# A change to a kernel

A Trainium2 kernel in raw Bass. Each change is traced through the code before it is run; then its result is given, and at the end why.

## The inputs

From the reference program:

~~~python
D_MODEL = 1024
BATCH = 1
SEQ = 512
DEPTH = 2
DEC_BATCH = 8
DEC_SEQ = 4
PAST_LEN = 4096
PAGE_SIZE = 128
MIX_WIDTH = D_MODEL
H_GLA = 4
DV_GLA = (MIX_WIDTH // 2) // H_GLA
DK_GLA = DV_GLA // 2
GATE_RANK = 16
GATE_TEMP = 16.0
H_RET = 4
DK_RET = (MIX_WIDTH // 2) // H_RET
DV_RET = DK_RET
D_FF = ((8 * D_MODEL // 3 + 127) // 128) * 128
CHUNK = 64
ROPE_BASE = 10000.0
EPS = 1e-6
PROJ_SIZES = (H_GLA * DK_GLA, H_GLA * DK_GLA, H_GLA * DV_GLA, H_GLA * DV_GLA, GATE_RANK,
              H_RET * DK_RET, H_RET * DK_RET, H_RET * DV_RET, H_RET * DV_RET)
PROJ_COLS = sum(PROJ_SIZES)
kernel_name = "hymba_gla_retnet_macaron_step"
_drawn_inputs = setup_inputs
def setup_inputs(seed: int = 0) -> dict:
    key = jax.random.key(seed)
    ks = jax.random.split(key, 16)
    f = jnp.float32
    nrm = lambda k, shape, s: jax.random.normal(k, shape, f) * s
    return {
        "x_prompt": nrm(ks[0], (BATCH, SEQ, D_MODEL), 1.0),
        "x_sample": nrm(ks[1], (DEC_BATCH, DEC_SEQ, D_MODEL), 1.0),
        "state_gla": nrm(ks[2], (DEPTH, DEC_BATCH, H_GLA, DK_GLA, DV_GLA), 2.0),
        "state_ret": nrm(ks[3], (DEPTH, DEC_BATCH, H_RET, DK_RET, DV_RET), 2.0),
        "norm_g": 1.0 + nrm(ks[4], (DEPTH, 6, D_MODEL), 0.05),
        "w1_gu": nrm(ks[5], (DEPTH, D_MODEL, 2 * D_FF), D_MODEL ** -0.5),
        "w1_down": nrm(ks[6], (DEPTH, D_FF, D_MODEL), D_FF ** -0.5),
        "w2_gu": nrm(ks[7], (DEPTH, D_MODEL, 2 * D_FF), D_MODEL ** -0.5),
        "w2_down": nrm(ks[8], (DEPTH, D_FF, D_MODEL), D_FF ** -0.5),
        "w_in": nrm(ks[9], (DEPTH, D_MODEL, PROJ_COLS), D_MODEL ** -0.5),
        "w_a2": nrm(ks[10], (DEPTH, GATE_RANK, H_GLA * DK_GLA), GATE_RANK ** -0.5),
        "b_a": nrm(ks[11], (DEPTH, H_GLA * DK_GLA), 0.1),
        "gn_gla": 1.0 + nrm(ks[12], (DEPTH, H_GLA * DV_GLA), 0.05),
        "gn_ret": 1.0 + nrm(ks[13], (DEPTH, H_RET * DV_RET), 0.05),
        "w_out": nrm(ks[14], (DEPTH, MIX_WIDTH, D_MODEL), MIX_WIDTH ** -0.5),
    }
def setup_inputs(seed=0):
    import zlib
    import numpy as np
    out = dict(_drawn_inputs(seed))
    spreads = {}
    factors = {}
    for name, (base, spread) in spreads.items():
        noise = np.random.default_rng([zlib.crc32(name.encode()), seed]).standard_normal(out[name].shape)
        drawn = base * np.exp(spread * noise) if base else spread * noise
        out[name] = __import__('jax').numpy.asarray(drawn.astype(out[name].dtype))
    for name, factor in factors.items():
        out[name] = (out[name] * factor).astype(out[name].dtype)
    return out
~~~

## The kernel

This version passes the check below. Parts that the changes do not touch are left out, as marked.

~~~python
from contextlib import ExitStack
import concourse.bass as bass
from concourse import mybir
F32 = mybir.dt.float32
F32R = mybir.dt.float32r
U8 = mybir.dt.uint8
ALU = mybir.AluOpType
ACT = mybir.ActivationFunctionType
AX = mybir.AxisListType
P = 128
EPS = 1e-6
LN_EXP = "natural_log_exp_and_others"
# ... lines 13 to 18 left out
PLAIN_GROUPS = 3
TERM_INPUTS = (4, 5, 6, 0, 1, 2, 3)
C_ORDER = ("c11", "u2", "u3", "u4_c22", "c12", "c21")
# ... lines 22 to 34 left out
def trunk_kernel(nc, x_prompt, x_sample, state_gla, state_ret, norm_g, w1_gu, w1_down, w2_gu, w2_down,
# ... lines 36 to 48 left out
    FF = w1_down.shape[1]
    KF = FF // P
# ... lines 51 to 55 left out
    DOWN_KT = [(KF + UNITS - 1 - u) // UNITS for u in range(UNITS)]
# ... lines 57 to 81 left out
    TILE0 = 2 * PLAIN_GROUPS
    NPAIR = KF - TILE0
    TH = T // 2
    KH = KD // 2
    NTERM = len(TERM_INPUTS)
    FIRST_HIGH = 4
    LATE = (NTERM - FIRST_HIGH) * KH
    AWAY0, AWAY1 = KF - LATE, KF - 1
    NAWAY = AWAY1 - AWAY0
    assert NPAIR % 2 == 0 and LATE == 12
# ... lines 92 to 103 left out
    S = NCH
# ... lines 105 to 119 left out
    with ExitStack() as ctx:
# ... lines 121 to 133 left out
        raw = sb("raw", [P, UNITS, UNIT_KT, P])
# ... lines 135 to 164 left out
        h_lo, h_hi = overlay(("h_lo", [P, KF, T], F32R), ("h_hi", [P, KF, T], F32R))
        _, t_2 = overlay(("ahead_of_t_2", [P, (LATE + TILE0) * T], F32), ("t_2", [P, KH, TH], F32))
        _, xn = overlay(("ahead_of_xn", [P, (KF + 9) * T], F32), ("xn", [P, 4, KH, TH], F32))
# ... lines 168 to 198 left out
        sb("h_place", [P, 2 * KF * T])
# ... lines 200 to 251 left out
        gate_scaled, up_scaled = sig("gate_scaled", 2 * TILE0), sig("up_scaled", 2 * TILE0)
        gate_silu, h_prod = sig("gate_silu", 2 * TILE0), sig("h_prod", 2 * TILE0)
        xn_ready, t_ready = sig("xn_ready", 2 * KD), sig("t_ready", 2 * 4)
        xb_high, xb_ready = sig("xb_high", 2 * NTERM), sig("xb_ready", 2 * NTERM)
        pair_loaded = [sem(f"pair_loaded{u}") for u in range(UNITS)]
        sum_ready, term_high, term_done = sig("sum_ready", 2 * NPAIR * 4), sig("term_high", 2 * NPAIR * NTERM), sig("term_done", 2 * NPAIR * NTERM)
        outer_ready, inner_ready = sig("outer_ready", 2 * (3 * NPAIR - 1)), sig("inner_ready", 2 * (4 * NPAIR + 1))
        kept_ready, c_ready = sig("kept_ready", 2 * NPAIR), sig("c_ready", 2 * NPAIR * len(C_ORDER))
        pair_silu, h_made = sig("pair_silu", 2 * NPAIR), sig("h_made", 2 * NPAIR)
        sent_away, fetched = sem("sent_away"), [sem(f"fetched{i}") for i in range(3)]
        hh_ready, h_ready = sig("hh_ready", 2 * KF), sig("h_ready", 2 * KF)
        in_read = sig("in_read", NIN)
        z_ready, z_abs, z_min = sig("z_ready", 1), sig("z_abs", 1), sig("z_min", 1)
        z_exp, z_ln, log_gate, b_ready = sig("z_exp", 1), sig("z_ln", 1), sig("log_gate", 1), sig("b_ready", 1)
        swapped, rot_parts, rotated = sig("swapped", 2 * HR), sig("rot_parts", 2 * HR), sig("rotated", 2 * HR)
        silu_done = sig("silu_done", HA)
        diff_ready, exp_ready, prod_ready = sig("diff_ready", NL + 1), sig("exp_ready", NL + 2), sig("prod_ready", NL + 2)
        diag_prod = sig("diag_prod", 1)
        scores_ready, scores_taken, a_zeroed = sig("scores_ready", NL + 2), sig("scores_taken", NL + 2), sig("a_zeroed", 1)
        NSTEP = NCH + 1
        turned, v_tok_ready, k_tok_ready = sig("turned", NSTEP + 1), sig("v_tok_ready", NCH), sig("k_tok_ready", NCH)
        qd_ready, q_zeroed, q_masked = sig("qd_ready", NCH - 1), sig("q_zeroed", 1), sig("q_masked", 1)
        ret_scores, a_ret_ready = sig("ret_scores", NSTEP), sig("a_ret_ready", NSTEP)
        state_delta, state_ready = sig("state_delta", NCH), sig("state_ready", NCH)
        o_ready, o_sq, o_ms = sig("o_ready", NSTEP), sig("o_sq", NSTEP), sig("o_ms", NSTEP)
        o_log, o_root, o_normed = sig("o_log", NSTEP), sig("o_root", NSTEP), sig("o_normed", NSTEP)
        o_turned, o_gated = sig("o_turned", NSTEP), sig("o_gated", NSTEP - 1)
        first_copied, first_gated = sig("first_copied", 1), sig("first_gated", 1)
        rows_spread = sig("rows_spread", 1)
        k_decayed, k_high, k_low = sig("k_decayed", 1), sig("k_high", 1), sig("k_low", 1)
        v_high, v_low = sig("v_high", 2), sig("v_low", 2)
        v_masked, s_delta, s_updated = sig("v_masked", HA), sig("s_delta", HA), sig("s_updated", HA)
        states_stored, states_loaded = sem("states_stored"), sem("states_loaded")
        oh_ready, ol_ready = sig("oh_ready", 3 * HA), sig("ol_ready", 3 * HA)
        y_turned, y_copied, y_copied_dve = sem("y_turned"), sem("y_copied"), sem("y_copied_dve")
        stored = sem("stored")
        block = ctx.enter_context(nc.Block())
        def out_slot(h):
            return (h % 2, h // 2) if h < HG else ((h - HG) // 2, 2 + (h - HG) % 2)
        CONV = (slice(0, TA), slice(TA, TP), slice(TP, T))
        def head_gain(l, h):
            return vecs[:, bass.ds(l * HG + ((V_GLA if h < HG else V_RET - HG) + h), 1)]
        def wait(eng, signal, l, i):
            eng.wait_ge(signal.sem, signal.at(l, i))
        def split_slot(u, half):
            return 2 * (u % 2) + half
        def half_units(kt):
            return (0, 0, (kt + 1) // 2), (1, (kt + 1) // 2, kt // 2)
        UNIT_ORDER = tuple((u, half) for u in range(UNITS) for half in range(2))
        PAIR_ORDER = ((0, 0), (1, 0), (0, 1), (1, 1)) + UNIT_ORDER[4:]
        def wait_unit(eng, g, u):
            eng.wait_ge(split_used[split_slot(u, 1)], 2 * g + (u // 2 + 2))
        def plain_end(l, f):
            return l * GROUPS + UP[f] + PLAIN_GROUPS
        def wait_pair(eng, l, f, n, u):
            eng.wait_ge(pair_loaded[u], 16 * ((2 * l + f) * (NPAIR // 2) + n // 2 + 1))
        HIGH_ORDER = ((4, 6, 0, 1, 5, 2, 3), (0, 1, 2, 3, 4, 5, 6))
# ... lines 309 to 317 stand in the diff
            wait(eng, term_high, l, (f * NPAIR + n) * NTERM + HIGH_ORDER[n > 0].index(j))
        def wait_done(eng, l, f, n, j):
            wait(eng, term_done, l, (f * NPAIR + n) * NTERM + j)
        def wait_term(eng, l, f, n, j):
            if (n, j) in POOL_LOWS:
                wait(eng, outer_ready, l, f * len(POOL_LOWS) + POOL_LOWS.index((n, j)))
# ... lines 324 to 330 stand in the diff
            if n:
                wait_done(eng, l, f, n - 1, j)
            elif j < SPLIT_SLOTS:
                eng.wait_ge(split_used[j], 2 * plain_end(l, f) + 1)
            elif (l, f) != (0, 0):
                wait_done(eng, l, f - 1, NPAIR - 1, j)
        def term_source(n, j):
            gate, up = 2 * (n % 2), 2 * (n % 2) + 1
            for i, term in SUM_TERM.items():
                if term == j:
                    return sum_place(n, i)
            return {0: raw[:, gate, 0:KH, :], 1: raw[:, gate, KH:KD, :], 6: raw[:, up, KH:KD, :]}[j]
        def low_place(t):
            return h_lo[:, (t + LATE) % KF, :]
        def xb_source(c_):
            return t_2[:, :, :] if c_ == 6 else xn[:, {0: 0, 1: 1, 2: 3, 3: 2, 4: 0, 5: 2}[c_], :, :]
        def wait_away(eng, l, f, t):
            eng.wait_ge(sent_away, 16 * ((2 * l + f) * NAWAY + t - AWAY0 + 1))
        def wait_in_tile(eng, l, t):
            wait_unit(eng, l * GROUPS + (WIN + (t - 1) // UNITS), (t - 1) % UNITS)
        def y_buf(q):
            return y_out if q == 1 else y
        held_ends = [sum(DOWN_KT[:u + 1]) * 2 * P for u in HELD_UNITS]
        needs = [min(n for n, end in enumerate(held_ends) if end >= min((k + 1) * T, held_ends[-1])) for k in range(KD)]
        HELD_PLACE = {k: n for k, n in enumerate(needs) if k == 0 or n != needs[k - 1]}
        STATS_BEHIND = {(l, q): (l, q - 1) if q else (l - 1, 2) for l in range(DEPTH) for q in range(3) if l or q}
        def wait_x(eng, l, q, a, k):
            if l == 0 and q == 0:
                eng.wait_ge(x_ready.sem, a * (KP + 1) + k // 2 + 1)
            else:
                eng.wait_ge(x_ready.sem, X0 + (l * 3 + q - 1) * 2 * KP + a * KP + k // 2 + 1)
        THIRD_OWN, LAST_OWN = {2: w_third}, {2: w_third, 3: w_fourth}
        def weight_place(u, half, k0, n, keep, own=None):
            if own is not None:
                return own[:, k0:k0 + n, 0, :], own[:, k0:k0 + n, 1, :]
            if keep:
                at = sum(DOWN_KT[:u]) + k0
                return held[:, at:at + n, 0, :], held[:, at:at + n, 1, :]
            s = split_slot(u, half)
            return w_hi[:, s, 0:n, :], w_lo[:, s, 0:n, :]
        def ahead_of_wait(eng):
            eng.wait_ge(loaded, LOADS)
        YD = KD // 2
        W = YD * P
        X0 = KD + 1
        STATE_DMAS = (3 + QT + HR) * 16
        STATE_LOADS = (QT + HR) * 16
        LOADS = 5 * 16
        @block.sync
        def _(sp):
            sp.dma_start(cst[:, :], consts[:, 0:TAB0]).then_inc(loaded, 16)
            for c_ in range(NCH // 2):
                sp.dma_start(x_tok[:, c_, :], x_prompt[0, c_ * P:(c_ + 1) * P, :]).then_inc(x_loaded[c_], 16)
            def unit(g, u, rows, kt):
                sp.wait_ge(split_ready[split_slot(u, 1)], 2 * g + (u // 2 + 1))
                sp.sem_inc(units_issued, 1)
                sp.dma_start(raw[:, u, 0:kt, :], rows.rearrange("(k p) m -> p k m", p=P)).then_inc(raw_ready[u], 16)
            def k_parts(g, w, l, cols, kts):
                k0 = 0
                for u in range(UNITS):
                    unit(g, u, w[l, k0 * P:(k0 + kts[u]) * P, cols], kts[u])
                    k0 += kts[u]
            def load_next(l, f, n, e, w_gu, w_down):
                u = 2 * (n % 2) + e
                if n < 2:
                    sp.wait_ge(split_ready[split_slot(u, 1)], 2 * plain_end(l, f) + (u // 2 + 1))
                elif e == 0:
                    wait_sum(sp, l, f, n - 2, 4)
                    wait_term(sp, l, f, n - 2, 1)
                else:
                    wait_term(sp, l, f, n - 2, 6)
                if n < NPAIR:
                    col = (TILE0 + n) * P + e * FF
                    sp.dma_start(raw[:, u, :, :], w_gu[l, :, col:col + P].rearrange("(k p) m -> p k m", p=P))\
                        .then_inc(pair_loaded[u], 16)
                else:
                    k0 = sum(DOWN_KT[:u])
                    sp.dma_start(raw[:, u, 0:DOWN_KT[u], :],
                                 w_down[l, k0 * P:(k0 + DOWN_KT[u]) * P, 0:P].rearrange("(k p) m -> p k m", p=P))\
                        .then_inc(raw_ready[u], 16)
            def send_away(l, f, t):
                wait(sp, h_ready, l, f * KF + t)
                sp.dma_start(h_away[2 * l + f, :, t - AWAY0, :], low_away[:, :].bitcast(F32)).then_inc(sent_away, 16)
            def fetch(l, f, part):
                wait_done(sp, l, f, NPAIR - 1, part)
                t0, t1 = AWAY0 + part * KH, min(AWAY0 + (part + 1) * KH, AWAY1)
                wait_away(sp, l, f, t1 - 1)
                sp.dma_start(h_lo[:, t0 - AWAY0:t1 - AWAY0, :].bitcast(F32), h_away[2 * l + f, :, t0 - AWAY0:t1 - AWAY0, :])\
                    .then_inc(fetched[part], 16)
            def ffn(l, f, w_gu, w_down):
                with sp.Fori(0, PLAIN_GROUPS) as i:
                    for u in range(UNITS):
                        unit(l * GROUPS + UP[f] + i, u, w_gu[l, :, bass.ds(i * (2 * P) + (u // 2 * P + u % 2 * FF), P)], KD)
                for n in range(2):
                    for e in range(2):
                        load_next(l, f, n, e, w_gu, w_down)
                load_next(l, f, 2, 0, w_gu, w_down)
                for n in range(NPAIR):
                    load_next(l, f, n + 2, 1, w_gu, w_down)
                    if AWAY0 <= TILE0 + n - 1 < AWAY1:
                        send_away(l, f, TILE0 + n - 1)
                    if n + 3 < NPAIR + 2:
                        load_next(l, f, n + 3, 0, w_gu, w_down)
                for part in range(3):
                    fetch(l, f, part)
                with sp.Fori(1, DOWN_GROUPS // 2) as m:
                    k_parts(l * GROUPS + DOWN[f] + m, w_down, l, bass.ds(m * P, P), DOWN_KT)
                if f == 0:
                    wait_done(sp, l, f, NPAIR - 1, 6)
                    sp.dma_start(tab[:, :], consts[:, TAB0:]).then_inc(tables_loaded, 16)
                with sp.Fori(DOWN_GROUPS // 2, DOWN_GROUPS) as m:
                    k_parts(l * GROUPS + DOWN[f] + m, w_down, l, bass.ds(m * P, P), DOWN_KT)
            for l in range(DEPTH):
                ffn(l, 0, w1_gu, w1_down)
                for j, (_, col) in enumerate(IN_GROUPS):
                    for u in range(UNITS):
                        unit(l * GROUPS + (WIN + j), u, w_in[l, :, col + u * P:col + (u + 1) * P], KD)
                for j in range(OUT_GROUPS):
                    for u in range(UNITS):
                        unit(l * GROUPS + (WOUT + j), u, w_out[l, :, j * (UNITS * P) + u * P:j * (UNITS * P) + (u + 1) * P], KD)
                    if j == 0:
                        sp.wait_ge(in_read.sem, l * NIN + NIN)
                        for h in range(HR):
                            sp.dma_start(ret_state[:, h, :, :], state_ret[l, :, h].rearrange("b k v -> k b v"))\
                                .then_inc(states_loaded, 16)
                        for q in range(QT):
                            sp.dma_start(gla_state[:, q, :, :], state_gla[l, :, 2 * q:2 * q + 2]
# ... lines 458 to 460 left out
            sp.wait_ge(y_copied, 4)
            sp.dma_start(y_rows[:, 0:2, :], y_tok[:, 0:2, :]).then_inc(stored, 16)
            sp.wait_ge(y_copied, 6)
            sp.dma_start(y_rows[:, 2:4, 0:W], y_tok[:, 2:4, 0:W]).then_inc(stored, 16)
            sp.wait_ge(y_copied_dve, 2)
            sp.dma_start(y_rows[:, 2:4, W:2 * W], y_tok[:, 2:4, W:2 * W]).then_inc(stored, 16)
            sp.wait_ge(y_copied, 7)
            sp.wait_ge(y_copied_dve, 3)
            sp.dma_start(y_sample.rearrange("b t d -> (b t) d"), y_tok[0:TS, NCH, :]).then_inc(stored, 16)
            sp.wait_ge(stored, 4 * 16)
        @block.gpsimd
        def _(pool):
            for s in range(SPLIT_SLOTS):
                pool.sem_inc(split_ready[s], 2)
            pool.wait_ge(loaded, LOADS)
            def group(g, kts, order=UNIT_ORDER, keep=(), own={}):
                for i, (u, half) in enumerate(order):
                    _, k0, n = half_units(kts[u])[half]
                    hi, lo = weight_place(u, half, k0, n, u in keep, own.get(u))
                    pool.wait_ge(hi_split, g * (2 * UNITS) + (i + 1))
                    pool.tensor_tensor(lo, raw[:, u, k0:k0 + n, :], hi.bitcast(F32), ALU.subtract)\
                        .then_inc(split_ready[split_slot(u, half)], 1)
            def spread_sample(l):
                wait(pool, in_read, l, NIN - 1)
                for n, src, dst in ((HA, v_t, v_spread), (HR, k_r, k_spread[:, 0:HR, :]), (QT, k_dec, k_spread[:, HR:HR + QT, :])):
                    o = pool.tensor_copy(dst.rearrange("p h (o t) -> p h o t", o=QUADS),
                                         src[:, :, TP:T].rearrange("p h (o t) -> p h o t", o=1).broadcast_to([P, n, QUADS, TS]))
                o.then_inc(rows_spread.sem, 1)
            def mask_queries(l):
                pool.wait_ge(tables_loaded, 16 * l + 16)
                wait(pool, o_ready, l, NCH - 2)
                pool.sem_inc(mask_begun, 1)
                pool.memset(acc[:, :], 0.0)
                pool.memset(v_tok[:, 0], 0.0).then_inc(q_zeroed.sem, 1)
                wait(pool, q_zeroed, l, 0)
                q_decay = c("q_decay").rearrange("p (h b t) -> p h b t", h=HR, b=1)[:, :, :, 0:DS]
                for n, src, dst in ((QT, q_dec, q_gla_s), (HR, q_r, q_ret_s)):
                    for b0, nb in ((0, NS - 1), (NS - 1, 1)):
                        t0, at, step_ = TP + b0 * DS, b0 * (TS + DS), (TS + DS if nb > 1 else DS)
                        scale = q_decay if n == HR else ones[:, 0:n * DS].rearrange("p (h b t) -> p h b t", h=n, b=1)
                        o = pool.tensor_tensor(
                            dst[:, :, at:at + nb * step_].rearrange("p h (b t) -> p h b t", b=nb)[:, :, :, 0:DS],
                            src[:, :, t0:t0 + nb * DS].rearrange("p h (b t) -> p h b t", b=nb),
                            scale.broadcast_to([P, n, nb, DS]), ALU.mult)
                o.then_inc(q_masked.sem, 1)
            def term_low(l, f, n, j):
                wait_high(pool, l, f, n, j)
                pool.tensor_tensor(term_lo[j], term_source(n, j), term_hi[j].bitcast(F32), ALU.subtract)\
                    .then_inc(outer_ready.sem, 1)
            for l in range(DEPTH):
                for f in range(2):
                    group(l * GROUPS + UP[f], FULL_KT, UNIT_ORDER if l or f else PAIR_ORDER, own=THIRD_OWN)
                    with pool.Fori(1, PLAIN_GROUPS) as i:
                        group(l * GROUPS + UP[f] + i, FULL_KT)
                    for n, j in POOL_LOWS:
                        if j == 6 and n + 1 < NPAIR:
                            wait_sum(pool, l, f, n + 1, 1)
# ... lines 518 to 523 stand in the diff
                        group(l * GROUPS + DOWN[f] + i, DOWN_KT)
                    group(l * GROUPS + DOWN[f] + KD - 1, DOWN_KT, keep=HELD_UNITS)
                    if f == 0:
                        wait(pool, a_high, l, 0)
                        pool.tensor_tensor(a_w[:, :, GR:2 * GR], a_raw[:, :, :], a_w[:, :, 0:GR].bitcast(F32),
                                           ALU.subtract).then_inc(a_split.sem, 1)
                        group(l * GROUPS + WIN, FULL_KT, own=THIRD_OWN)
                        with pool.Fori(1, len(IN_GROUPS)) as i:
                            group(l * GROUPS + WIN + i, FULL_KT)
                        spread_sample(l)
                        mask_queries(l)
                        group(l * GROUPS + WOUT, FULL_KT)
                        group(l * GROUPS + WOUT + 1, FULL_KT, own=LAST_OWN)
        @block.tensor
        def _(pe):
            for s in range(SPLIT_SLOTS):
                pe.sem_inc(split_used[s], 1)
            def wait_split(g, u, half):
                pe.wait_ge(split_ready[split_slot(u, half)], 2 * g + (u // 2 + 3))
            def products(wh, wl, hi, lo, kx, bank, start, stop, parts=(0, 1), turn=0):
                for n, (w, v, k) in enumerate(((wh, hi, kx), (wh, lo, (kx + turn) % KF), (wl, hi, kx))):
                    for a in parts:
                        mm = pe.matmul(bank_part(bank, a), w, v[:, k, TOK[a]], start=(start and n == 0),
                                       stop=(stop and n == 2))
                return mm
            def unit(g, u, kt, hi, lo, k0, bank, first, last, before_k=None, halves=(0, 1), turn=0):
                for half, h0, n in half_units(kt):
                    if half not in halves:
                        continue
                    s = split_slot(u, half)
                    wait_split(g, u, half)
                    for k in range(n):
                        if before_k:
                            before_k(k0 + h0 + k)
                        mm = products(w_hi[:, s, k, :], w_lo[:, s, k, :], hi, lo, k0 + h0 + k, bank, first and h0 + k == 0,
                                      last and h0 + k == kt - 1, turn=turn)
                    mm.then_inc(split_used[s], 1)
            def keep_clock_up(n, bank):
                for _ in range(n):
                    pe.matmul(ps[:, bank, 0:2 * P], ones, cst[:, 0:2 * P], start=True, stop=True)
            def pre_stats(l, q):
                wait(pe, xsq_step, l, q * KP + KP - 1)
                for cols, place in STATS_PLACE:
                    mm = pe.matmul(place, ones, x_sq[:, 0, cols], start=True, stop=True)
                mm.then_inc(pre_sum.sem, 1)
            def up_chunk(g, par):
                for j in range(2):
                    unit(g, 2 * par + j, KD, xs_hi, xs_lo, 0, 4 * par + 2 * j, True, True)
            def late_sums(n, j):
                return [(n, SUM_TERM[i]) for i, bank in SUM_BANK[min(n, 2)].items() if bank == j and SUM_TERM[i] > j]
            def pair_terms(l, f, n):
                i = f * NPAIR + n
                for j, c_ in enumerate(TERM_INPUTS):
                    wait_term(pe, l, f, n, j)
                    if n == 0:
                        wait(pe, xb_ready, l, f * NTERM + j)
                        if j in (0, 4):
                            wait(pe, up_scaled, l, f * TILE0 + TILE0 - 2 + j // 4)
                    elif j == 0:
                        wait(pe, kept_ready, l, i - 1)
                    else:
                        wait_c(pe, l, f, n - 1, ("c11", "u2", "u4_c22", "u3", "c12", "c21")[j - 1])
# ... lines 586 to 635 left out
            def ffn(l, f):
# ... lines 637 to 639 left out
                elif l == 0:
# ... lines 641 to 644 left out
                for i in range(1, PLAIN_GROUPS):
                    for par in range(2):
                        wait(pe, up_scaled, l, f * TILE0 + 2 * i + par - 2)
                        up_chunk(g0 + i, par)
                for n in range(NPAIR):
                    pair_terms(l, f, n)
                wait_c(pe, l, f, NPAIR - 1, "u4_c22")
                def wait_h(k):
                    if not AWAY0 <= k < AWAY1:
                        wait(pe, h_ready, l, f * KF + k)
                    elif (k - AWAY0) % KH == 0:
# ... lines 656 to 761 left out
            def turn(l, c_):
# ... lines 763 to 767 left out
                elif c_ == 1:
                    wait(pe, o_normed, l, 0)
                elif c_ == 2:
# ... lines 771 to 899 left out
            def step(l, kind, c_):
                if kind == "turn":
                    turn(l, c_)
                elif kind == "scores":
# ... lines 904 to 1031 left out
        def _(act):
# ... lines 1033 to 1061 left out
            def pre_norm(l, q, first=0):
# ... lines 1063 to 1085 left out
                elif q == 1:
# ... lines 1087 to 1094 left out
            def plain_tile(l, f, t):
                wait(act, gate_scaled, l, f * TILE0 + t)
                act.activation(tmp[:, 0, :], tmp[:, 0, :], ACT.Silu).then_inc(gate_silu.sem, 1)
            def plain_high(l, f, t):
                wait(act, h_prod, l, f * TILE0 + t)
                act.activation(h_hi[:, t, :], tmp[:, 0, :], ACT.Copy).then_inc(hh_ready.sem, 1)
            def term_split(l, f, n, j):
                if j in (0, 1):
                    wait_pair(act, l, f, n, 2 * (n % 2))
                elif j == 6:
# ... lines 1105 to 1118 left out
            def keep(l, f, n):
                wait_done(act, l, f, n, 0)
                if n:
                    wait_c(act, l, f, n - 1, "u2")
                else:
                    wait(act, up_scaled, l, f * TILE0 + TILE0 - 1)
# ... lines 1125 to 1128 left out
            def pair_high(l, f, n):
                wait(act, h_made, l, f * NPAIR + n)
                act.activation(h_hi[:, TILE0 + n, :], tmp[:, 1, :], ACT.Copy).then_inc(hh_ready.sem, 1)
            def down_split(l, f, u, half):
                wait_done(act, l, f, NPAIR - 1, split_slot(u, half))
                split_high(l * GROUPS + DOWN[f], u, DOWN_KT, (half,))
            def pair_window(l, f, n):
                more = n + 1 < NPAIR
# ... lines 1137 to 1140 left out
                else:
# ... lines 1142 to 1145 left out
                    plain_tile(l, f, TILE0 - 1)
                    xb_split(l, f, 2)
                    plain_high(l, f, TILE0 - 1)
# ... lines 1149 to 1156 left out
            def up(l, f):
                act.preload_act_table(ACT.Silu)
                g = l * GROUPS + UP[f]
                for t in range(TILE0 - 1):
# ... lines 1161 to 1165 left out
                    elif t == 3:
                        xb_split(l, f, 6)
                    if t < TILE0 - 2:
# ... lines 1169 to 1172 left out
                for n in range(NPAIR):
                    pair_window(l, f, n)
                pair_high(l, f, NPAIR - 1)
# ... lines 1176 to 1183 left out
            def split_before(l, q, g0, m):
# ... lines 1185 to 1187 left out
                elif m + 2 == KD - 1:
                    split_high(g0 + (m + 2) // UNITS, (m + 2) % UNITS, FULL_KT, (0,), own=w_fourth)
            def split_behind(l, q, g0, m):
# ... lines 1191 to 1194 left out
                elif m + 2 < KD - 1:
                    split_high(g0 + (m + 2) // UNITS, (m + 2) % UNITS, FULL_KT, own=w_third if m + 2 == KD - 2 else None)
                elif m + 2 < KD:
# ... lines 1198 to 1259 left out
            def act_step(l, kind, c_):
# ... lines 1261 to 1271 left out
                elif kind == "squares":
# ... lines 1273 to 1279 left out
                elif kind == "root":
# ... lines 1281 to 1321 left out
            def store_sample_state(l, i):
# ... lines 1323 to 1327 left out
                elif h % 2:
# ... lines 1329 to 1421 left out
        def _(dve):
            def pre_low(l, q, a, k):
                wait(dve, xh_ready, l, (2 * q + a) * KD + k)
                dve.scalar_tensor_tensor(out=xs_lo[:, k, TOK[a]], in0=x[:, k, TOK[a]], scalar=gain(l, 2 * q, k),
                                         in1=xs_hi[:, k, TOK[a]].bitcast(F32), op0=ALU.mult, op1=ALU.subtract)\
                   .then_inc(xs_ready.sem, 1)
            def add_x_squares(l, q):
                for n, (to, frm, size, ready, step) in enumerate(((0, 2, 2, 1, None), (4, 6, 2, 3, None), (0, 4, 2, None, 1),
                                                                  (0, 1, 1, None, 2))):
                    if ready is not None:
                        wait(dve, xsq_ready, l, q * KP + ready)
                    if step is not None:
                        wait(dve, xsq_step, l, q * KP + step)
                    dve.tensor_tensor(x_sq[:, to:to + size, :], x_sq[:, to:to + size, :], x_sq[:, frm:frm + size, :], ALU.add)\
                       .then_inc(xsq_step.sem, 1)
            def plain_scale(l, f, t):
                u = 2 * (t % 2) + 1
                wait(dve, pre_ready, l, 2 * f)
                wait_unit(dve, l * GROUPS + UP[f] + t // 2, u)
                dve.tensor_tensor(tmp[:, 0, :], pair(u - 1), rstd_pre[:, :], ALU.mult).then_inc(gate_scaled.sem, 1)
                dve.tensor_tensor(tmp[:, 1, :], pair(u), rstd_pre[:, :], ALU.mult).then_inc(up_scaled.sem, 1)
            def plain_product(l, f, t):
                wait(dve, gate_silu, l, f * TILE0 + t)
                wait(dve, up_scaled, l, f * TILE0 + t)
                dve.tensor_tensor(tmp[:, 0, :], tmp[:, 0, :], tmp[:, 1, :], ALU.mult).then_inc(h_prod.sem, 1)
            def plain_low(l, f, t):
                wait(dve, hh_ready, l, f * KF + t)
                dve.tensor_tensor(low_place(t), tmp[:, 0, :], h_hi[:, t, :].bitcast(F32), ALU.subtract)\
                   .then_inc(h_ready.sem, 1)
                wait(dve, h_ready, l, f * KF + t)
            def norm_inputs(l, f):
                for k in range(KD):
                    half = slice(2 * (k // KH), 2 * (k // KH) + 2)
                    dve.scalar_tensor_tensor(out=xn[:, half, k % KH, :], in0=x[:, k, :].rearrange("p (h t) -> p h t", h=2),
                                             scalar=gain(l, 4 * f, k),
                                             in1=rstd_pre[:, :].rearrange("p (h t) -> p h t", h=2),
                                             op0=ALU.mult, op1=ALU.mult).then_inc(xn_ready.sem, 1)
            def xb_low(l, f, i):
                c_ = TERM_INPUTS[i]
                wait(dve, xb_high, l, f * NTERM + i)
                dve.tensor_tensor(xb[:, c_, 1], xb_source(c_), xb[:, c_, 0].bitcast(F32), ALU.subtract)\
                   .then_inc(xb_ready.sem, 1)
            def input_sum(l, f, i):
                if i == 1:
                    wait(dve, xn_ready, l, f * KD + KD - 1)
                    wait(dve, xb_ready, l, f * NTERM)
                    o = dve.tensor_tensor(xn[:, 0], xn[:, 1], xn[:, 0], ALU.subtract)
                elif i == 2:
                    wait(dve, t_ready, l, f * 4)
                    o = dve.tensor_tensor(t_2[:, :, :], xn[:, 3], xn[:, 0], ALU.subtract)
                elif i == 3:
                    o = dve.tensor_tensor(xn[:, 1], xn[:, 3], xn[:, 1], ALU.subtract)
                else:
                    wait(dve, t_ready, l, f * 4 + 1)
                    wait(dve, xb_ready, l, f * NTERM + 1)
# ... lines 1477 to 1486 stand in the diff
                    wait(dve, kept_ready, l, f * NPAIR + n - 1)
                else:
                    wait_c(dve, l, f, n - 1, "c11" if i == 1 else "u2")
            def term_sum(l, f, n, i):
                gate, up_ = 2 * (n % 2), 2 * (n % 2) + 1
                wait_pair(dve, l, f, n, gate)
                wait_pair(dve, l, f, n, up_)
                wait_place_read(l, f, n, i)
                a11, a12, a21, a22 = raw[:, gate, 0:KH, :], raw[:, gate, KH:KD, :], raw[:, up_, 0:KH, :], raw[:, up_, KH:KD, :]
                if i == 1:
                    o = dve.tensor_tensor(sum_place(n, 1), a21, a22, ALU.add)
                elif i == 2:
                    wait_sum(dve, l, f, n, 1)
                    o = dve.tensor_tensor(sum_place(n, 2), sum_place(n, 1), a11, ALU.subtract)
                elif i == 3:
                    o = dve.tensor_tensor(sum_place(n, 3), a11, a21, ALU.subtract)
                else:
                    wait_sum(dve, l, f, n, 2)
                    o = dve.tensor_tensor(sum_place(n, 4), a12, sum_place(n, 2), ALU.subtract)
                o.then_inc(sum_ready.sem, 1)
            def term_low(l, f, n, j):
                wait_high(dve, l, f, n, j)
                dve.tensor_tensor(term_lo[j], term_source(n, j), term_hi[j].bitcast(F32), ALU.subtract)\
                   .then_inc(inner_ready.sem, 1)
            def take_c(l, f, n, which):
                wait_done(dve, l, f, n, {"c11": 1, "u2": 2, "u3": 4, "u4_c22": 3, "c12": 5, "c21": 6}[which])
                if which == "c11":
                    wait(dve, kept_ready, l, f * NPAIR + n)
                    o = dve.tensor_tensor(tmp[:, 0, 0:TH], ps[:, 1, 0:TH], kept, ALU.add)
                elif which == "u2":
                    o = dve.tensor_tensor(u_2, ps[:, 2, 0:TH], kept, ALU.add)
                elif which == "u3":
                    wait_c(dve, l, f, n, "u2")
                    o = dve.tensor_tensor(u_3, ps[:, 4, 0:TH], u_2, ALU.add)
                elif which == "u4_c22":
                    wait_c(dve, l, f, n, "u3")
                    o = dve.tensor_tensor(tmp[:, :, TH:T], ps[:, 3:4, 0:TH].broadcast_to([P, 2, TH]),
                                          acc[:, :].rearrange("p (u t) -> p u t", u=2), ALU.add)
                elif which == "c12":
                    wait_c(dve, l, f, n, "u4_c22")
                    o = dve.tensor_tensor(tmp[:, 0, TH:T], ps[:, 5, 0:TH], tmp[:, 0, TH:T], ALU.add)
                else:
                    o = dve.tensor_tensor(tmp[:, 1, 0:TH], ps[:, 6, 0:TH], u_3, ALU.add)
                o.then_inc(c_ready.sem, 1)
            def pair_product(l, f, n):
                wait_c(dve, l, f, n, "c21")
                wait(dve, pair_silu, l, f * NPAIR + n)
                dve.tensor_tensor(tmp[:, 1, :], tmp[:, 1, :], tmp[:, 0, :], ALU.mult).then_inc(h_made.sem, 1)
            def pair_low(l, f, n):
                t = TILE0 + n
                wait(dve, hh_ready, l, f * KF + t)
                wait(dve, h_made, l, f * NPAIR + n)
                if t < AWAY0 or t == AWAY1:
                    if t == AWAY1:
                        wait_done(dve, l, f, NPAIR - 1, 2)
                    place = low_place(t)
                else:
                    if t > AWAY0:
                        wait_away(dve, l, f, t - 1)
                    place = low_away[:, :]
                dve.tensor_tensor(place, tmp[:, 1, :], h_hi[:, t, :].bitcast(F32), ALU.subtract).then_inc(h_ready.sem, 1)
            def pair_window(l, f, n):
                more = n + 1 < NPAIR
                if n:
                    take_c(l, f, n - 1, "c21")
                    pair_product(l, f, n - 1)
                    if more:
                        term_sum(l, f, n + 1, 3)
                    pair_low(l, f, n - 1)
                    take_c(l, f, n, "c11")
                    if more:
                        term_sum(l, f, n + 1, 1)
                        term_sum(l, f, n + 1, 2)
                    take_c(l, f, n, "u2")
                    if more:
                        term_sum(l, f, n + 1, 4)
                        term_low(l, f, n + 1, 2)
                        term_low(l, f, n + 1, 3)
                    take_c(l, f, n, "u3")
                    take_c(l, f, n, "u4_c22")
                    if more:
                        term_low(l, f, n + 1, 4)
                    take_c(l, f, n, "c12")
                    if more:
                        term_low(l, f, n + 1, 5)
                else:
                    plain_scale(l, f, TILE0 - 1)
                    xb_low(l, f, 3)
                    term_low(l, f, 0, 3)
# ... lines 1576 to 1589 stand in the diff
            def up(l, f):
                behind = {1: lambda: norm_inputs(l, f),
                          2: lambda: (xb_low(l, f, 0), xb_low(l, f, 1), input_sum(l, f, 1), input_sum(l, f, 2)),
                          3: lambda: (xb_low(l, f, 2), input_sum(l, f, 3), input_sum(l, f, 4))}
                for t in range(TILE0 - 1):
                    plain_scale(l, f, t)
                    plain_product(l, f, t)
# ... lines 1597 to 1603 stand in the diff
                for n in range(NPAIR):
                    pair_window(l, f, n)
                take_c(l, f, NPAIR - 1, "c21")
                pair_product(l, f, NPAIR - 1)
                pair_low(l, f, NPAIR - 1)
            def add_squares(l, q, m):
                if m == 0 or m == KD - 1:
                    return
                wait(dve, y_sq, l, Y_AT[q] + m)
                if m > 1:
                    wait(dve, acc_step, l, q * (KD - 2) + m - 2)
                cols = TOK[0] if q == 1 and m == KD - 2 else slice(0, T)
                dve.tensor_tensor(acc[:, cols], sq[:, 0, :] if m == 1 else acc[:, cols], sq[:, m % 2, cols], ALU.add)\
                   .then_inc(acc_step.sem, 1)
            def residual(l, q, pre=None):
                def wait_place(k):
                    if k in HELD_PLACE:
                        wait(dve, held_used, l, q // 2 * len(HELD_UNITS) + HELD_PLACE[k])
                for a in range(2):
                    n = TOK[a].stop - TOK[a].start
                    wait(dve, post_ready, l, 2 * q + a)
                    def scale_y(j):
                        yj = y_buf(q)[:, 2 * j:2 * j + 2, TOK[a]]
                        dve.tensor_tensor(yj, yj, acc[:, TOK[a]].rearrange("p (k t) -> p k t", k=1).broadcast_to([P, 2, n]),
                                          ALU.mult).then_inc(y_scaled.sem, 1)
                    def add_y(j):
                        wait(dve, y_scaled, l, (2 * q + a) * KP + j)
                        xj = x[:, 2 * j:2 * j + 2, TOK[a]]
                        dve.tensor_tensor(xj, xj, y_buf(q)[:, 2 * j:2 * j + 2, TOK[a]], ALU.add).then_inc(x_ready.sem, 1)
                    for j in (0, 2):
                        scale_y(j)
                        scale_y(j + 1)
                        add_y(j)
                        add_y(j + 1)
                        if pre is not None:
                            for k in range(j * 2, j * 2 + 4):
                                if a == 0 and q != 1:
                                    wait_place(k)
                                pre_low(*pre, a, k)
                if pre is not None:
                    add_x_squares(*pre)
            def take_tile(l, t):
                if t:
                    wait_in_tile(dve, l, t)
                else:
                    wait(dve, a_done, l, 0)
                src, r = pair(IN_BANK[t] // 2), rstd_pre[:, :]
                if t == 0:
                    dve.tensor_tensor(tmp[0:2 * GR, 0, :], src[0:2 * GR], r[0:2 * GR], ALU.mult).then_inc(in_read.sem, 1)
                    return
                kind, i = IN_GROUPS[(t - 1) // UNITS][0], (t - 1) % UNITS
                out = {"qk_a": qk_a, "v_a": v_t, "q_r": q_r, "k_r": k_r, "v_r": v_t, "g_a": g_t, "g_r": g_t}[kind]
# ... lines 1656 to 1670 left out
            def exponents(l, s):
                if s == "q":
                    return
                wait(dve, prod_ready, l, STEPS.index(s) - 1)
# ... lines 1675 to 1687 left out
            def products(l, s):
                queries, keys = qk_a[:, 0:QT, :], qk_a[:, QT:2 * QT, :]
                j = STEPS.index(s)
# ... lines 1691 to 1695 left out
                elif s == "k":
# ... lines 1697 to 1708 left out
            def take_scores(l, n):
# ... lines 1710 to 1713 left out
                for p in range(2):
# ... lines 1715 to 1730 left out
                    elif n == NL:
# ... lines 1732 to 1853 left out
            def mask_values(l, i):
# ... lines 1855 to 1857 left out
                elif i == 0:
# ... lines 1859 to 1878 left out
            def dve_step(l, kind, c_):
                if kind == "turn":
                    turn_keys(l, c_)
                elif kind == "scores":
                    decay_scores(l, c_)
                elif kind == "state":
                    update_states(l, c_)
                elif kind == "squares":
                    sum_squares(l, c_)
                elif kind == "root":
# ... lines 1889 to 2056 left out
    return tab, np.concatenate(parts, 1).astype(np.float32), [float(g) for g in gam]
# ... lines 2058 to 2080 left out
~~~

## The check

Each version is built for the chip and then run in the instruction-level simulator with its race detector on. The run must end, and the outputs must be finite and agree with the reference within bounds. A version can fail by a data race, a semaphore race, a deadlock, NaN or inf, wrong values, a read of memory that it has not written, or a refusal by the build. The simulator fills memory that was never written with NaN and refuses most reads of bytes that still belong to an earlier tile. The race detector takes semaphore waits and drains, with what follows from them, as order. Queue order serves between TensorE's matmuls and transposes, except in the row-tile case below; on another engine it does not order a compute instruction's write after an earlier compute instruction's read, whatever the distance. It also counts as data races, when nothing orders them, two engines on one PSUM bank and 32-partition quadrant, reads included; two matmuls from different row tiles of one tiling mode into one bank and quadrant; and two Pool instructions in which different Q7 cores both read or both write the same 16 partitions, the cores being counted from each operand's start partition. A wait on an engine's compute instruction covers its earlier compute instructions. Most reads of SBUF or PSUM bytes last written under another tensor's name are refused, padding included.

## Change 1, to the kernel above

~~~diff
--- before.py
+++ after.py
@@ -309,9 +309,9 @@
         DVE_LOWS = ((0, 4), (0, 6), (0, 5), (0, 2), (0, 3)) + tuple((n, j) for n in range(1, NPAIR) for j in (2, 3, 4, 5))
         POOL_LOWS = ((0, 0), (0, 1), (1, 0), (1, 1)) + tuple(
             (m, j) for n in range(1, NPAIR) for m, j in ((n, 6), (n + 1, 0), (n + 1, 1)) if m < NPAIR)
-        SUM_ORDER = (3, 1, 2, 4)
+        SUM_ORDER = ((3, 1, 2, 4), (1, 2, 4, 3), (3, 1, 2, 4))
         SUM_TERM = {1: 3, 2: 2, 3: 4, 4: 5}
-        SUM_BANK = ({1: 3, 2: 2, 3: 1, 4: 0}, {1: 3, 2: 2, 3: 7, 4: 4}, {1: 1, 2: 0, 3: 7, 4: 2})
+        SUM_BANK = ({1: 3, 2: 2, 3: 1, 4: 0}, {1: 7, 2: 2, 3: 3, 4: 4}, {1: 1, 2: 0, 3: 7, 4: 2})
         def sum_place(n, i):
             return ps[:, SUM_BANK[min(n, 2)][i], :].rearrange("p (k m) -> p k m", k=KH)
         def wait_high(eng, l, f, n, j):
@@ -324,7 +324,7 @@
             else:
                 wait(eng, inner_ready, l, f * len(DVE_LOWS) + DVE_LOWS.index((n, j)))
         def wait_sum(eng, l, f, n, i):
-            wait(eng, sum_ready, l, (f * NPAIR + n) * 4 + SUM_ORDER.index(i))
+            wait(eng, sum_ready, l, (f * NPAIR + n) * 4 + SUM_ORDER[min(n, 2)].index(i))
         def wait_c(eng, l, f, n, which):
             wait(eng, c_ready, l, (f * NPAIR + n) * len(C_ORDER) + C_ORDER.index(which))
         def wait_slot(eng, l, f, n, j):
@@ -518,6 +518,8 @@
                         elif j == 6:
                             wait(pool, h_ready, l, f * KF + TILE0 + n - 1)
                         elif (n, j) == (1, 0):
+                            wait(pool, h_ready, l, f * KF + TILE0 - 1)
+                        elif (n, j) == (1, 1):
                             wait(pool, xb_ready, l, f * NTERM + NTERM - 1)
                         term_low(l, f, n, j)
                     with pool.Fori(0, DOWN_GROUPS - 1) as i:
@@ -1477,10 +1479,10 @@
                     o = dve.tensor_tensor(xn[:, 2], xn[:, 2], t_2[:, :, :], ALU.subtract)
                 o.then_inc(t_ready.sem, 1)
             def wait_place_read(l, f, n, i):
-                if n == 0 or (n, i) == (1, 3):
+                if n == 0 or (n, i) == (1, 1):
                     wait(dve, up_scaled, l, f * TILE0 + TILE0 - 2 + n)
                 elif n == 1:
-                    wait_c(dve, l, f, 0, {1: "u4_c22", 2: "u2", 4: "u3"}[i])
+                    wait_c(dve, l, f, 0, {3: "u4_c22", 2: "u2", 4: "u3"}[i])
                 elif i == 3:
                     wait_term(dve, l, f, n - 1, 4)
                 elif i == 2:
@@ -1576,14 +1578,16 @@
                     xb_low(l, f, 4)
                     plain_product(l, f, TILE0 - 1)
                     xb_low(l, f, 5)
+                    term_sum(l, f, 1, 1)
                     plain_low(l, f, TILE0 - 1)
                     take_c(l, f, n, "c11")
                     take_c(l, f, n, "u2")
+                    term_sum(l, f, 1, 2)
                     xb_low(l, f, 6)
                     take_c(l, f, n, "u3")
+                    term_sum(l, f, 1, 4)
                     take_c(l, f, n, "u4_c22")
-                    for i in SUM_ORDER:
-                        term_sum(l, f, 1, i)
+                    term_sum(l, f, 1, 3)
                     take_c(l, f, n, "c12")
                     for j in (2, 3, 4, 5):
                         term_low(l, f, 1, j)
@@ -1597,7 +1601,7 @@
                     plain_low(l, f, t)
                     if t in behind:
                         behind[t]()
-                for i in SUM_ORDER:
+                for i in SUM_ORDER[0]:
                     term_sum(l, f, 0, i)
                 for j in (4, 6, 5, 2):
                     term_low(l, f, 0, j)
~~~

### Trace

1. The diff, hunk by hunk.
- `SUM_ORDER` becomes per-n. Pair 1 uses (1, 2, 4, 3); pairs 0 and 2 onward keep (3, 1, 2, 4).
- `SUM_BANK[1]`: sum 1 moves from bank 3 to bank 7, and sum 3 from bank 7 to bank 3.
- `wait_sum`: the index comes from `SUM_ORDER[min(n, 2)]`, on semaphore `sum_ready`.
- Pool lows: (1, 0) now waits `h_ready` of tile TILE0 - 1. The `xb_ready` wait moves to (1, 1).
- `wait_place_read`: (1, 1) takes the `up_scaled` wait, and (1, 3) takes `u4_c22`.
- DVE window 0: sums of pair 1 are spread out: 1 before `plain_low`, 2 after `u2`, 4 after `u3`, 3 after `u4_c22`.
- `up`: the loop runs over `SUM_ORDER[0]`.

2. Numbers. D_FF = (2857 // 128) * 128 = 2816, so KF = 22, TILE0 = 6 and NPAIR = 16. LATE = 12 gives AWAY0 = 10. T = 544 and TH = 272.

3. Does `sum_ready` count match its waits? For l = f = 0, pair 0 increments indices 0..3 for sums 3, 1, 2, 4. Pair 1 increments index 4 for sum 1, 5 for sum 2, 6 for sum 4 and 7 for sum 3. Window 0 issues them in exactly that order. Pair 2 issues 3, 1, 2, 4 in window 1, indices 8..11. All of them are DVE increments in program order, so the count is coherent.

4. Is bank 7 free for sum 1 of pair 1? The last plain tile is t = 5, u = 3, so `pair(3)` is the last up product. `wait_place_read` waits `up_scaled` at f*6 + 6 - 2 + 1, which is tile 5. `plain_scale(l, f, TILE0 - 1)` heads the same window and raises it. The read is finished, so the write is ordered. The operands are `a21` and `a22` in `raw[:, 3]`, guarded by `wait_pair(dve, l, f, n, up_)`. Those loads depend only on the plain groups being split, so this earlier position makes no cycle.

5. Banks 2, 4 and 3. Sum 2 waits `u2`, the reader of bank 2. Sum 4 waits `u3`, the reader of bank 4. Sum 3 waits `u4_c22`, the reader of bank 3. Each take precedes its sum in the DVE queue. Sum 2 reads bank 7 behind `wait_sum(dve, l, f, n, 1)`, and sum 4 reads bank 2 behind the wait for sum 2. Each DVE instruction has at most one PSUM input and writes fp32, so the operands are legal.

6. Does PE overwrite bank 3 in pair 1 before term 4 is read? `late_sums(1, 3)` now yields sum 3's term, since its bank is 3 and 4 > 3. The place that consumes this list is left out. The low of (1, 4) is already issued in DVE window 0, so such a wait could not close a cycle.

7. Is bank 7 free when pair 2's sum 3 is written? `wait_term(dve, l, f, n - 1, 4)` covers the low of (1, 4). The term that reads bank 7 is now term 3. Its DVE low is issued ahead, in `for j in (2, 3, 4, 5)`, and itself waits for high (1, 3). Both reads are covered.

8. Pool waits. `h_ready` of tile 5 comes from `plain_low` in DVE window 0, which needs no Pool low of pair 1. `xb_ready` index 6 comes from `xb_low(l, f, 6)`, behind takes `c11` and `u2` of pair 0. Those takes need products 0..2 of pair 0, whose Pool lows (0, 0) and (0, 1) stand before (1, 0) in the Pool queue. No cycle appears.

9. Who frees `raw`? Sums read it as well as the splits. Sum 3 is `sum_place(n, 3), a11, a21`, and for pair 1 `a11` is `raw[:, 2, 0:KH, :]`. That slot is reloaded by `load_next(l, f, 3, 0, ...)`: u = 2 * (3 % 2) + 0 = 2. Its guards are `wait_sum(sp, l, f, n - 2, 4)` and `wait_term(sp, l, f, n - 2, 1)`, with n - 2 = 1.

10. Before the change, sum 4 was the last of the four, so waiting for it covered sum 3. Now `wait_sum(…, 1, 4)` is satisfied at index 6, and sum 3 is index 7. DVE issues `take_c u3`, sum 4, `take_c u4_c22`, then sum 3. The SP wait thus passes with a take and sum 3's read of `raw[:, 2, 0:KH]` still ahead.

11. Does the other guard close it? `wait_term(sp, l, f, 1, 1)` waits on Pool's `outer_ready` for (1, 1). That low needs high (1, 1), `xb_ready` 6 and Pool's earlier lows. `xb_low` 6 precedes sum 4 on DVE, so it says nothing of sum 3. High (1, 1) reads `raw` directly and its slot waits `wait_done(0, 1)`. `HIGH_ORDER[1]` puts it before high (1, 4), the split that needs sum 3. The rest of the ACT window is left out. A preceding ACT wait on `c12` could cover sum 3, but no printed line shows one.

12. Do SP's own earlier waits cover it? In the loop with n = 0, `load_next(l, f, 2, 1)` waits term (0, 6), a DVE low from `up`. `send_away` needs 10 <= 5, which is false. The next instruction is load (3, 0). Nothing there follows sum 3.

13. The other half, `raw[:, 3]` holding `a21`, is reloaded by load (3, 1) behind `wait_term(1, 6)`. Pool's (1, 6) first does `wait_sum(pool, l, f, 2, 1)`, index 9, which is past index 7. That half is ordered. Other pairs keep sum 4 last, so their gate loads stay safe. Pair 1 occurs in each of the four ffn runs.

14. Weighing. The DMA writing `raw[:, 2, :, :]` for pair 3 has no printed order after the DVE read in `term_sum(l, f, 1, 3)`. The Trainium skill treats a DMA and a vector engine as independent unless a semaphore joins them, so this is an unordered write after read. Should the DMA land first, sum 3 would also hold wrong weights, but the detector would meet the race itself. The bank moves and Pool waits hold as far as printed. The remaining doubt is the unseen ACT order before high (1, 1). The forecast is a data race on `raw` gate slot 2.

Verdict before the run: it fails with a data race (chance of passing: 10 in 100).

### Result

The version failed with a data race.

~~~text
RaceCondition: Single-core race (core 0)
READ(raw) without proper synchronization with prior op WRITE(raw) that updates pair_loaded2 to 32, but this READ only waited on pair_loaded2 >= 16. The prior op is SDMA packets on HWDGE queue of SP (qSPDynamicHW) engines 0,1,2,3,4,5,6,7,8,9,10,11,12,13,14,15 (#21 on engine 0).
Prior Instruction I-111 :  SP DMACopy wait:S[outer_ready]>=4 out=[dt.float32@raw_set+2048:[[4096, 128], [128, 8], [1, 128]]] in=[dt.float32@in_w1_gu_dram_set+1152:[[5632, 128], [720896, 8], [1, 128]]] queue=qSPDynamicHW mode=Copy oob_is_err=True cce_op=AluOpType.bypass single_packet=False ant_dge_precooked=True  update:S[pair_loaded2]+=16
Current Instruction I-24325 : DVE TensorTensor wait:S[c_ready]>=4 out=[dt.float32@ps_set+1536:[[4096, 128], [1, 512]]] in=[dt.float32@raw_set+2048:[[4096, 128], [1, 512]], dt.float32@raw_set+3072:[[4096, 128], [1, 512]]] op=AluOpType.subtract  update:S[sum_ready]++1
~~~

## Trying a fix

Steps 9 to 11 found this. I-111 is load (3, 0), released at outer_ready 4, low (1, 1); I-24325 is sum 3, a11 minus a21, behind c_ready 4, `u4_c22`. `load_next` must wait for each pair's last sum: sum 3 for pair 1, otherwise 4.

~~~diff
--- before.py
+++ after.py
@@ -396,5 +396,5 @@
                     sp.wait_ge(split_ready[split_slot(u, 1)], 2 * plain_end(l, f) + (u // 2 + 1))
                 elif e == 0:
-                    wait_sum(sp, l, f, n - 2, 4)
+                    wait_sum(sp, l, f, n - 2, SUM_ORDER[min(n - 2, 2)][-1])
                     wait_term(sp, l, f, n - 2, 1)
                 else:
~~~

SP now waits for index 7 of `sum_ready` before load (3, 0), so all of pair 1's sums have read `raw[:, 2]`; other pairs still wait for sum 4. Sum 3 needs pair 0's takes only, never pair 3's load, so no cycle appears. Up slots stay behind Pool's wait for the next pair's sum 1. The remaining risk is a hidden clash on bank 3 or 7, where PE and ACT lines are left out. Chance of passing: 86 in 100.

The patched version passed the check.

The run confirms that the reload's race is gone and no other was reported; it was not a chip run. The patch cures the fault. Load (3, 0) can no longer start before sum 3. No hunk was tested alone. Corrections: "takes only" omits pair 1's own loads (`wait_pair`); sum 1 reads slot 3, not `raw[:, 2]`; "Up slots" fails for pair 0, behind a DVE low, and pair 15, behind `h_ready`.

## Why change 1 failed

A wait on a compute instruction covers that instruction and earlier compute instructions of its engine, none later; the rule comes from the stated check. Before the change sum 4 closed every pair in `SUM_ORDER`, so naming it covered all four sums; the splits that read the gate slot stand behind `wait_term`. A chip would be exposed too: the Trainium skill's overview calls unsynchronised concurrent access a real hazard, and the sum could take pair 3's weights. No chip run shows it.

The trace in hindsight. The forecast was right and by the right cause. Steps 9 and 10 decided it; step 13 rightly cleared slot 3. Step 11 left a possible ACT wait on `c12` open because that window is left out; the message settles that nothing ordered the pair. Step 6 rested on the left-out use of `late_sums` and on "already issued", which does not show that the low completed. The patched version keeps the bank moves and Pool waits, and the check found no fault in them.

To carry over. When a change reorders operations on one engine, find each wait that names one of them as a stand-in for the whole set, such as the wait before a buffer reload, and check that it still names the last one issued, or that another wait covers the rest.
